# A change to a kernel

A Trainium2 kernel in raw Bass. Each change is traced through the code before it is run; then its result is given, and at the end why.

## The inputs

From the reference program:

~~~python
D_MODEL = 1024
BATCH = 1
SEQ = 512
DEPTH = 1
N_MIXERS = 3
NORM_EPS = 1e-6
RW_HEAD = 64
RW_HEADS = D_MODEL // RW_HEAD
RW_WIDTH = RW_HEADS * RW_HEAD
RW_DECAY_RANK = 64
RW_AAA_RANK = 64
RW_VRES_RANK = 32
RW_GN_EPS = 64e-5
SSD_EXPAND = 2
SSD_WIDTH = SSD_EXPAND * D_MODEL
SSD_HEAD = 64
SSD_HEADS = SSD_WIDTH // SSD_HEAD
SSD_GROUPS = 8
SSD_STATE = 128
SSD_CONV = 4
SSD_CHUNK = 128
SSD_CONV_DIM = SSD_WIDTH + 2 * SSD_GROUPS * SSD_STATE
SB_HEAD = 64
SB_HEADS = D_MODEL // SB_HEAD
SB_WIDTH = SB_HEADS * SB_HEAD
SB_BLOCK = 128
SB_SCALE = 1.0 / math.sqrt(SB_HEAD)
CTX_LEN = 256
GRID_W = 64
F_WIDTH = D_MODEL // 2
F_GROUPS = 4
F_GROUP_DIM = F_WIDTH // F_GROUPS
HEAD_DIM = 64
NA_WIDTH = D_MODEL - F_WIDTH
NA_HEADS = NA_WIDTH // HEAD_DIM
MIX_WIDTH = F_WIDTH + NA_WIDTH
IN_COLS = 2 * F_WIDTH + 4 * NA_WIDTH
WIN_ROWS_MAX = 8
WIN_COLS = 16
EPS = 1e-6
NEG_INF = -1e30
_drawn_inputs = setup_inputs
def setup_inputs(seed=0):
    out = dict(first_inputs(seed))
    for name, value in second_inputs(seed + 1).items():
        if name != "x":
            out[name + "_2"] = value
    return out
def setup_inputs(seed=0):
    import zlib
    import numpy as np
    out = dict(_drawn_inputs(seed))
    spreads = {}
    factors = {'l0_w_up': 5.234,
     'l0_k_k': 3.035,
     'l0_gn_b': 8.0,
     'norm_g_2': 7.303,
     'b_ada_2': 3.648,
     'q_norm_g_2': 8.0,
     'k_norm_g_2': 8.0,
     'rel_bias_2': 46.808}
    for name, (base, spread) in spreads.items():
        noise = np.random.default_rng([zlib.crc32(name.encode()), seed]).standard_normal(out[name].shape)
        drawn = base * np.exp(spread * noise) if base else spread * noise
        out[name] = __import__('jax').numpy.asarray(drawn.astype(out[name].dtype))
    for name, factor in factors.items():
        out[name] = (out[name] * factor).astype(out[name].dtype)
    return out
~~~

## The kernel

This version passes the check below. Parts that the changes do not touch are left out, as marked.

~~~python
import math
from contextlib import ExitStack
import numpy as np
import concourse.bass as bass
from concourse import mybir
T, D, P = 512, 1024, 128
KT, NT = D // P, T // P
PAIRS, HEADS, HD = 8, 16, 64
BLK = 16
LEVELS = 2
CH, NE = 64, T // 64
BATCHES, UNITS = 4, 16
# ... lines 13 to 16 left out
CTX, NAH, GW, GH = 256, 8, 64, 8
# ... lines 18 to 24 left out
CONST = {}
# ... lines 26 to 38 left out
def shape_constants():
# ... lines 40 to 45 left out
        at, w = CONST[name]
# ... lines 47 to 62 left out
    for tile in (0, 1, 3):
        q, k = 16 * tile + cl, 16 * tile - 8 + key
        first = np.clip(q - 8, 0, GW - 16)
# ... lines 66 to 69 left out
    at = np.concatenate([np.arange(GH, GH + 252), np.arange(1, 4), [0]])
    w = 2 * np.pi * (((at % GH * GW + at // GH)[:, None] * np.arange(T // 2 + 1)[None, :]) % T) / T
    dft = np.zeros((T // 2 + P, T))
# ... lines 73 to 75 left out
def rwkv_then_grid_block(nc, x, vecs, consts, dft_t, near, w_in, w_up, a_up, w_out,
# ... lines 77 to 79 left out
    MUL, ADD, SUB, MAX = ALU.mult, ALU.add, ALU.subtract, ALU.max
    stack = ExitStack()
    with stack:
        def sem(name):
            return stack.enter_context(nc.semaphore(name))
        END, SMALL_W = 53208, 652
        arena_byte = (nc.sbuf_base + 31) // 32 * 32
        arena = stack.enter_context(nc.sbuf_tensor("arena", [P, END], f32))
# ... lines 88 to 91 left out
            def take(self, width, parts=P):
                at = self.at
                self.at += width
                assert self.at <= self.end, (self.at, self.end)
                return arena[0:parts, at:at + width]
# ... lines 97 to 100 left out
        WR = [fixed.take(2048) for _ in range(3)]
# ... lines 102 to 107 left out
        def con(name):
            at, w = CONST[name]
            return CON[:, at:at + w]
# ... lines 111 to 138 left out
        U256 = small(4)
# ... lines 140 to 189 left out
        GMG = [arena[:, at:at + 1024].rearrange("p (h c n) -> p h c n", h=2, c=4) for at in (lts_at, lts_at + 1024)] +\
            [GM[g % 4] for g in range(2, GROUPS)]
        MROW = arena[:, ht_at + 2048:ht_at + 2304]
# ... lines 193 to 201 left out
        YT = [yt3[:, 1024 * i:1024 * i + 1024] for i in range(3)] + [arena[:, xi0 + 2048:xi0 + 3072]]
# ... lines 203 to 207 left out
        sa_out, s_out = [SA_BANK[:, a:a + 256].rearrange("p (c n) -> p c n", c=4) for a in (0, 256)]
        dlo = Room(base, base + 16384)
        XNP = dlo.take(KT * PADT).rearrange("p (c t) -> p c t", c=KT)
        MIX = XNP[:, :, 0:T]
# ... lines 212 to 226 stand in the diff
        GATE = gate_flat.rearrange("p (c t) -> p c t", c=8)
        CX = gate_flat[:, 0:2048].rearrange("p (t n) -> p t n", t=2)
        CNT = gate_flat[:, 2048:4096].rearrange("p (c t) -> p c t", c=KT)
        CNJ = gate_flat[:, 2048:3072]
        X1 = arena[:, b0:b0 + 4096].rearrange("p (t n) -> p t n", t=NT)
        dhi = Room(b0 + 4096, END)
        VP = dhi.take(7 * 512).rearrange("p (t n) -> p t n", t=7)
        XNHI, XNLO = [[rounded(f"{n}{c}", at + c * T, T) for c in range(KT)]
# ... lines 235 to 241 stand in the diff
            return bass.AP(a.tensor, a.offset + step * (n - 1), [list(a.ap[0]), [-step, n]])
        BM = dhi.take(3 * NAH * WIN).rearrange("p (v h n) -> p v h n", v=3, h=NAH)
        MXHI, MXLO = [[rounded(f"{n}{c}", (v_at if c < 4 else ut_at + 2048) + 2048 * lo + c % 4 * T, T)
                       for c in range(KT)] for n, lo in (("mix_hi", 0), ("mix_lo", 1))]
        W2LO = [rounded(f"w_out2_lo{i}", wr_at + 2048 * i, 2048) for i in range(3)]
        pr = dhi.at
        w2hi = [rounded(f"w_out2_hi{i}", at, 2048) for i, at in enumerate((pr, pr + 2048, b0 + 4096))]
# ... lines 249 to 255 stand in the diff
        PB = [datt.take(512) for _ in range(4)]
        PT = [datt.take(512) for _ in range(4)]
        RGATE = GX[:, 0:512].rearrange("p (c n) -> p c n", c=4)
        RSUM = GX[:, 512:1024]
        FIN = DROOT[1]
        bank_full = [sem(f"bank_full{b}") for b in range(8)]
        bank_free = [sem(f"bank_free{b}") for b in range(8)]
        weights_here = [sem(f"weights_here{s}") for s in range(3)]
        consts_rest = sem("consts_rest")
        consts_here, ups_here, x_again, ctx_here, rel_here, wx_here = [
            sem(n) for n in ("consts_here", "ups_here", "x_again", "ctx_here", "rel_here", "wx_here")]
        x_here = [sem(f"x_here{t}") for t in range(NT)]
        out_stored = [sem(f"out_stored{i}") for i in range(4)]
        act_steps, dve_steps, pool_steps = sem("act_steps"), sem("dve_steps"), sem("pool_steps")
        k_inverse, k_spread = sem("k_inverse"), sem("k_spread")
        x_summed, x_rooted, dx_ready, low_scaled = [sem(n) for n in ("x_summed", "x_rooted", "dx_ready", "low_scaled")]
        x_squared, x_scaled, mixed = sem("x_squared"), sem("x_scaled"), sem("mixed")
        k_scaled, k_squared = sem("k_scaled"), sem("k_squared")
        csum_ready, decays_ready, kmod_ready, rk_ready, kappa_ready, bonus_done = [
# ... lines 275 to 280 stand in the diff
            sem(n) for n in ("weights_rounded", "weights_split", "mix_rough", "mix_rounded")]
        vectors_ready, gate_tanh, c_tanh = [sem(n) for n in ("vectors_ready", "gate_tanh", "c_tanh")]
        y_zeroed, ab_ready, inverted, expanded = [sem(n) for n in ("y_zeroed", "ab_ready", "inverted", "expanded")]
        inv_out = [sem(f"inv_out{b}") for b in range(2)]
        lt_back = [sem(f"lt_back{b}") for b in range(2)]
        lt_out = [sem(f"lt_out{i}") for i in range(2)]
        inv_back = [sem(f"inv_back{b}") for b in range(2)]
        mods_block, pv_done, sums_inverted = sem("mods_block"), sem("pv_done"), sem("sums_inverted")
        sums_spread = sem("sums_spread")
        mods_copied = sem("mods_copied")
        z_ready, y_ready, x_grown, x_added = [[sem(f"{n}{l}") for l in range(LEVELS)] for n in
                                              ("z_ready", "y_ready", "x_grown", "x_added")]
        rhs_ready, values_made, rhs_copied, sa_ready, sa_copied, v_beside, y_made, s_made, s_updated, y_copied = [
            sem(n) for n in ("rhs_ready", "values_made", "rhs_copied", "sa_ready", "sa_copied", "v_beside", "y_made", "s_made",
                             "s_updated", "y_copied")]
        centred, gn_squared, gn_sums, gn_root, y_normed, bv_ready, y_gated = [
            sem(n) for n in ("centred", "gn_squared", "gn_sums", "gn_root", "y_normed", "bv_ready", "y_gated")]
        n2_root, cn_root, cn_ready, xn_ready, mods_ready, pads_ready, gdiag_ready = [
            sem(n) for n in ("n2_root", "cn_root", "cn_ready", "xn_ready", "mods_ready", "pads_ready", "gdiag_ready")]
        qk_squared, qk_done = sem("qk_squared"), sem("qk_done")
        gate2_tanh, bm_ready, masked, out_ready, folded, sines_out = [
            sem(n) for n in ("gate2_tanh", "bm_ready", "masked", "out_ready", "folded", "sines_out")]
        def cols(w, a, n):
            return w.rearrange("(k p) n -> p k n", p=P)[:, :, a:a + n], w.shape[0] // P, n
        stream = [cols(w_in, 4 * D, P)]
        for first in (D, 0):
# ... lines 307 to 321 left out
        def block_view(n):
            _, k, w = stream[n]
            return WR[n % 3][:, 0:k * w].rearrange("p (k n) -> p k n", k=k)
        class Steps:
            def __init__(self, eng, s):
                self.eng, self.s, self.n = eng, s, 0
            def did(self, ins):
                ins.then_inc(self.s, 1)
                self.n += 1
            def wait(self):
                self.eng.wait_ge(self.s, self.n)
            def own(self, ins):
                self.did(ins)
                self.wait()
        where, uses = {}, [0] * 8
        block_key = {}
        def arrived(eng, key):
            b, n = where[key]
            eng.wait_ge(bank_full[b], n)
            return banks[b]
        def free(ins, key):
            ins.then_inc(bank_free[where[key][0]], 1)
        def stored(eng, key):
            b, n = where[key]
            eng.wait_ge(bank_free[b], n)
# ... lines 347 to 369 left out
        def _(pe):
            mm = nc.tensor.matmul
            taken = [0]
            def weights():
                n = taken[0]
                taken[0] += 1
                pe.wait_ge(weights_here[n % 3], 16 * (n // 3 + 1))
                return block_view(n)
# ... lines 378 to 384 left out
            def next_bank(key, n=6):
                turn[0] = (turn[0] + 1) % n
                return out_bank(key, turn[0])
            def full(ins, key):
                ins.then_inc(bank_full[where[key][0]], 1)
                block_key[taken[0] - 1] = key
            def split_weights():
                if taken[0] in SPLIT_A:
                    pe.wait_ge(weights_split, SPLIT_A.index(taken[0]) + 1)
                else:
                    pe.wait_ge(weights_split_d, SPLIT_D.index(taken[0]) + 1)
# ... lines 396 to 398 left out
            def split_product(o, w_lo, w_hi, x_lo, x_hi, k):
                wk = slice(k * P, (k + 1) * P)
# ... lines 401 to 403 left out
            def accumulate(o, lhs, rhs, n=KT):
                for k in range(n):
                    last = mm(o, lhs(k), rhs(k), start=(k == 0), stop=(k == n - 1))
                return last
# ... lines 408 to 463 left out
            def first_l(c):
                pe.wait_ge(ab_ready, c + 1)
                o = [next_bank(("lt", c, h)) for h in range(2)]
                for j in range(NT):
                    at = slice(j * P, (j + 1) * P)
                    for h in range(2):
                        last = mm(o[h][:, at], AB[side[h], c, at], AR[side[h], 0, c, at], start=True, stop=True,
                                  skip_group_check=True)
# ... lines 472 to 521 left out
            def off_product(g, l):
# ... lines 523 to 530 left out
                for i in range(4):
                    for h in range(2):
                        last = mm(z_out[l][side[h], i, :], GMG[g][side[h], h, i, 0:CH],
                                  halves(XSG[g][side[h], 0, i, :], BLK << l, 0), start=True, stop=True,
                                  skip_group_check=True)
# ... lines 536 to 539 left out
            def grow(g, l):
                pe.wait_ge(y_ready[l], g + 1)
                for i in range(4):
                    for h in range(2):
                        xt, y = XSG[g][side[h], 1, i, :], YL[side[h], l, i, :]
                        if l < LEVELS - 1:
                            mm(corners[l][0][side[h], i, :], xt, halves(y, BLK << l, 0), start=True, stop=True,
                               skip_group_check=True)
                        last = mm(corners[l][1][side[h], i, :], y, halves(xt, BLK << l, 1), start=True, stop=True,
                                  skip_group_check=True)
                last.then_inc(x_grown[l], 1)
            def rhs_values(g, i):
# ... lines 552 to 554 left out
                for h in range(2):
                    k = side[1 - h]
                    last = mm(rhs_out[side[h], i, :], GMG[g][k, h, i, 0:CH],
                              VC[k, e, (4 * hb + i) * HD:(4 * hb + i + 1) * HD], start=(i == 0), stop=(e == 0),
                              skip_group_check=True)
# ... lines 560 to 625 left out
            def turn_mods(n):
                pe.wait_ge(mods_copied, n + 1)
                for h in range(2):
                    at = 256 + 4 * n + 2 * h
                    last = mm(banks[MODS_BANK][:, at:at + 2], MROW[:, h * P:(h + 1) * P], con("pick"), start=True, stop=True,
                              skip_group_check=True)
                if n == 11:
                    last.then_inc(bank_full[MODS_BANK], 1)
            def turn_y(j, piece):
# ... lines 635 to 641 left out
                for a in range(2):
                    for e in range(2):
                        first = (h * 512 + e * 256 if src is YT[j] else e * 512 + h * 256) + a * P
# ... lines 645 to 788 left out
            def project_v(nb):
                w = weights()
                for b3 in range(3):
                    o = next_bank(("vv", nb, b3))
                    for i, t in enumerate(V_TILES[2 * b3:2 * b3 + 2]):
                        oi = o[:, i * 256:(i + 1) * 256]
# ... lines 795 to 810 left out
            def beside(p):
                for m in range(p * A_PAIR, (p + 1) * A_PAIR):
# ... lines 813 to 818 left out
                    slot = (taken[0] - 1) % 3
# ... lines 820 to 824 left out
            def scores(p):
# ... lines 826 to 831 left out
                for i in range(2):
                    mm(o[i][:, 0:WIN], q[i], KTP[rows[i], c, qt * P:qt * P + WIN], start=True, stop=True,
                       skip_group_check=True)
# ... lines 835 to 843 left out
            def take_values(p):
# ... lines 845 to 853 left out
                for i in range(4):
                    t = qt + i if i < 2 else 3 + i
                    for h in range(2):
                        last = mm(o[HD * h:HD * h + HD, c * P:(c + 1) * P], VP[:, t, (2 * c + h) * HD:(2 * c + h + 1) * HD],
                                  PT[(2 * p + h) % 4][:, i * P:(i + 1) * P], start=(i == 0), stop=(i == 3),
                                  skip_group_check=True)
# ... lines 860 to 866 left out
            for p in range(PU + 2):
# ... lines 868 to 871 left out
                    turn_probs(2 * p - 1)
                if p >= 2:
                    take_values(p - 2)
                if p < PU:
# ... lines 876 to 937 stand in the diff
            def fetch_inverse(b):
                sp.wait_ge(inv_out[b], 16)
                for q in range(2):
                    for s in range(2):
                        for h in range(2):
                            first = (4 * b + 2 * q + s) * P * BLK * BLK + h * 2 * T * BLK
                            src = bass.AP(inv_dram.tensor, first, [[BLK, CH], [CH * BLK, 2 * NE], [1, BLK]])
# ... lines 945 to 949 left out
            for n, (src, k, w) in enumerate(stream):
# ... lines 951 to 960 left out
                sp.dma_start(block_view(n), src).then_inc(weights_here[n % 3], 16)
# ... lines 962 to 969 left out
                if n == 46:
                    sp.dma_start(NEAR, near).then_inc(rel_here, 16)
                    for cl in range(16):
                        src = bass.AP(rel_bias.tensor, RBPAD + 7 - cl, [[31, GH], [RB + 2 * RBPAD, NAH], [1, RBW]])
                        sp.dma_start(REL[cl * GH:(cl + 1) * GH, :], src).then_inc(rel_here, 16)
            for i in range(8):
                nb, th = divmod(i, 2)
# ... lines 977 to 982 left out
        def _(act):
# ... lines 984 to 986 left out
            first = CONST["eps"][0] + CONST["eps"][1]
            act.dma_start(CON[:, 0:first], consts[:, 0:first]).then_inc(consts_here, 16)
# ... lines 989 to 995 left out
            act.dma_start(CON[:, first:], consts[:, first:]).then_inc(consts_rest, 16)
            act.wait_ge(consts_here, 32)
            act.wait_ge(x_summed, 2)
            own.wait()
            A(rstd, ssq, ACT.Sqrt, bias=eps, scale=1.0 / D).then_inc(x_squared, 1)
            act.wait_ge(x_rooted, 1)
            for t in (2, 3):
                act.wait_ge(x_here[t], 16)
                A(V[:, t, :], V[:, t, :], ACT.Copy, scale=rstd[:, t:t + 1]).then_inc(x_scaled, 1)
# ... lines 1005 to 1008 left out
            def round_weights(i):
                n = (SPLIT_A + SPLIT_D)[i]
                act.wait_ge(weights_here[n % 3], 16 * (n // 3 + 1))
                A(WHI[n % 3][:, :], WR[n % 3][:, 0:1024], ACT.Copy).then_inc(weights_rounded, 1)
            def round_mix(m, c):
                act.wait_ge(mix_rough, KT * nth_split[m] + c + 1)
                A(XHI[m][c][:, :], MIXES[m][:, c, :], ACT.Copy).then_inc(mix_rounded, 1)
# ... lines 1016 to 1122 left out
            def copy_rhs(g):
                act.wait_ge(rhs_ready, g + 1)
                A(RH, rhs_out, ACT.Copy).then_inc(rhs_copied, 1)
            def copy_sa(g):
                act.wait_ge(sa_ready, g + 1)
                for h in range(2):
                    A(SAV[side[h], g % 2, :, h, :], sa_out[side[h]], ACT.Copy).then_inc(sa_copied, 1)
            def copy_y(g):
# ... lines 1131 to 1133 left out
                A(YT[e // 2][:, at:at + 256].rearrange("p (c n) -> p c n", c=4), y_out, ACT.Copy).then_inc(y_copied, 1)
            def copy_mods(g, k):
                n = MODS_BY[g].get(k, 12)
                if n < 12:
                    act.wait_ge(mods_block, n + 1)
                    A(MROW, banks[MODS_BANK][:, 0:256], ACT.Copy).then_inc(mods_copied, 1)
# ... lines 1140 to 1144 left out
            def root_y(j):
                act.wait_ge(gn_sums, j + 1)
                A(GST[:, 128 + 16 * j:144 + 16 * j], GST[:, 64 + 16 * j:80 + 16 * j], ACT.Sqrt, bias=gn_eps,
                  scale=1.0 / HD).then_inc(gn_root, 1)
# ... lines 1149 to 1233 left out
            def round_xn():
                stored(act, ("xT", 3, 1))
                for c in range(KT):
                    A(XNHI[c][:, :], XNP[:, c, HD:HD + T], ACT.Copy).then_inc(xn_rounded, 1)
# ... lines 1238 to 1256 left out
            def take_beside(i):
                name, c = BESIDE[i]
                o = arrived(act, (name, c))
                if name == "f":
                    if c:
                        act.wait_ge(folded, c)
                    free(A(FIN, o[:, :], ACT.Copy), (name, c))
                else:
                    A(GATE[:, c, :], o[:, :], ACT.Tanh, scale=0.5).then_inc(gate2_tanh, 1)
            for p in range(PU + 1):
# ... lines 1267 to 1270 left out
                for n in (2 * p, 2 * p + 1):
# ... lines 1272 to 1274 left out
                    free(A(PB[n % 4][:, WIN:512], banks[where["s", n][0]][:, WIN:512], ACT.Exp, bias=nm,
# ... lines 1276 to 1278 left out
            def round_mx(c):
                A(MXHI[c][:, :], MIX[:, c, :], ACT.Copy).then_inc(mx_rounded, 1)
            def round_w2(i):
                n = len(stream) - 4 + i
# ... lines 1283 to 1299 stand in the diff
            round_w2(2)
            arrived(act, ("z", 0, 1))
            round_w2(3)
        @block.vector
        def _(dve):
            TT, TS, STT = nc.vector.tensor_tensor, nc.vector.tensor_scalar, nc.vector.scalar_tensor_tensor
            own = Steps(dve, dve_steps)
            own.did(nc.vector.memset(CST, 0.0))
            own.did(nc.vector.memset(SILC, 0.0))
            own.did(nc.vector.memset(HT[:, :, 0:1], 0.0))
            for t in (1, 3):
                dve.wait_ge(x_here[t], 16)
                x2 = V[:, t, :].rearrange("p (a b) -> p a b", a=2)
                nc.vector.tensor_tensor_reduce(out=XI[1][:, 2 * t:2 * t + 2, :], in0=x2, in1=x2, scale=1.0, scalar=0.0,
                                               op0=MUL, op1=ADD, accum_out=ssq[:, t:t + 1]).then_inc(x_summed, 1)
            dve.wait_ge(consts_here, 32)
            own.did(TS(HVEC, VECS[:, VEC["w0"]:VEC["w0"] + 2 * KT], 0.5, None, MUL))
            own.did(TS(HKA, VECS[:, VEC["k_a"]:VEC["k_a"] + KT], 0.5, None, MUL))
            TS(NKA, VECS[:, VEC["k_a"]:VEC["k_a"] + KT], -0.5, 1.0, MUL, ADD).then_inc(vectors_ready, 1)
# ... lines 1319 to 1327 left out
            def split_mix(m, c):
                dve.wait_ge(mix_rounded, KT * nth_split[m] + c + 1)
                TT(XLO[m][c][:, :], MIXES[m][:, c, :], XHI[m][c][:, :].bitcast(f32), SUB).then_inc(mixed, 1)
            own.wait()
            for c in range(KT + 2):
                if c < KT:
                    stored(dve, ("hT", c))
                    TT(DX[:, c, :], HT[:, c, 0:T], HT[:, c, 1:T + 1], SUB).then_inc(dx_ready, 1)
# ... lines 1336 to 1367 left out
            def solve(b, part):
                xo = XO[b][:, :, 0]
                if part == 0:
# ... lines 1371 to 1373 left out
                    own.wait()
# ... lines 1375 to 1381 left out
            for c in range(KT):
# ... lines 1383 to 1391 left out
                TT(csum, csum, MID[:, 0:NE].unsqueeze(2).broadcast_to([P, NE, CH]), SUB).then_inc(csum_ready, 1)
# ... lines 1393 to 1403 left out
                STT(a8, a8, -1.0, E1[:, :, 0:CH], MUL, MUL).then_inc(ab_ready, 1)
# ... lines 1405 to 1459 left out
            def centre(j):
# ... lines 1461 to 1463 left out
                TT(heads_of(YT[j]), heads_of(YT[j]), bc(stat(0, j)), SUB).then_inc(centred, 1)
            def finish_y(j, h):
# ... lines 1466 to 1470 left out
                STT(y, y, 0.5, GT[:, 4 * h:4 * h + 4, j * P:(j + 1) * P], MUL, MUL).then_inc(y_gated, 1)
# ... lines 1472 to 1482 left out
            def sum_y(j):
                dve.wait_ge(gn_squared, j + 1)
                nc.vector.tensor_reduce(stat(1, j), heads_of(SQ), AX.X, ADD).then_inc(gn_sums, 1)
# ... lines 1486 to 1559 left out
            for i, key in enumerate(ITEMS):
                n = CTX if key[0] == "ck" else T
                if i == 4:
                    for c in range(KT):
                        dve.wait_ge(xn_rounded, c + 1)
                        TT(XNLO[c][:, :], XNP[:, c, HD:HD + T], XNHI[c][:, :].bitcast(f32), SUB).then_inc(xn_split, 1)
# ... lines 1566 to 1572 left out
                free(TS(head_dst(i), arrived(dve, key)[:, 0:n], g, None, MUL), key)
# ... lines 1574 to 1576 left out
            def gate_beside(i):
                c = BESIDE[i][1]
                dve.wait_ge(gate2_tanh, i + 1)
                free(STT(GATE[:, c, :], GATE[:, c, :], 1.0, arrived(dve, ("g2", c))[:, :], ADD, MUL), ("g2", c))
            def fold(i):
# ... lines 1582 to 1584 left out
                for at, first, last in ((0, GH, GH + 251), (252, 1, 3)):
                    n = last - first + 1
                    mirror = T + GH - 1 - last if at == 0 else GH - last
                    a, b = o[:, first:first + n], turned_round(o[:, mirror:mirror + n])
                    TT(UE[:, c, at:at + n], a, b, ADD)
# ... lines 1590 to 1602 stand in the diff
                if n >= 4:
                    arrived(dve, ("pt", n - 4))
                if n >= 4:
                    stored(dve, ("s", n - 4))
                m = MXN[:, 2 * (n % 4):2 * (n % 4) + 1]
                m2 = MXN[:, 2 * (n % 4) + 1:2 * (n % 4) + 2]
                own.own(nc.vector.tensor_reduce(m, o[:, WIN:512], AX.X, MAX))
                own.own(nc.vector.tensor_tensor_reduce(
                    out=PB[n % 4][:, 0:WIN], in0=o[:, 0:WIN], in1=BM[:, (0, 1, 1, 2)[qt], h, :], scale=1.0, scalar=m,
                    op0=ADD, op1=MAX, accum_out=m2))
                TS(MXN2[:, n % 4:n % 4 + 1], m2, -1.0, None, MUL).then_inc(masked, 1)
            def copy_turned_probs(n):
# ... lines 1615 to 1621 left out
                free(nc.vector.tensor_copy(PT[n % 4], o[:, :]), ("pt", n))
# ... lines 1623 to 1646 left out
            own.did(nc.vector.memset(UO[:, :, 255:256], 0.0))
            dve.wait_ge(bm_ready, 1)
            for p in range(PU + 3):
# ... lines 1650 to 1660 left out
                    gate_out(p // 4 - 1)
                if 1 <= p < PU + 1:
                    copy_turned_probs(2 * p - 2)
                    copy_turned_probs(2 * p - 1)
# ... lines 1665 to 1672 stand in the diff
            def split_mx(c):
                dve.wait_ge(mx_rounded, 4 + c + 1)
# ... lines 1675 to 1683 stand in the diff
            for h in range(2):
                free(nc.vector.tensor_copy(GX[:, 512 * h:512 * h + 512], arrived(dve, ("gx", h))[:, :]), ("gx", h))
            for i in range(8):
                nb, th = divmod(i, 2)
# ... lines 1688 to 1690 left out
                o = arrived(dve, ("z", nb, th)).rearrange("p (j n) -> p j n", j=2)
                if i >= 4:
                    dve.wait_ge(out_stored[i % 4], 16)
                free(TT(OUTB[i % 4], o, GX[:, nb * 256:(nb + 1) * 256].unsqueeze(1).broadcast_to([P, 2, 256]), MUL),
                     ("z", nb, th))
        @block.gpsimd
        def _(pool):
            TT, TS = nc.gpsimd.tensor_tensor, nc.gpsimd.tensor_scalar
            own = Steps(pool, pool_steps)
            def split_w(i):
                n = SPLIT_A[i]
                pool.wait_ge(weights_rounded, i + 1)
                TT(WLO[n % 3][:, :], WR[n % 3][:, 0:1024], WHI[n % 3][:, :].bitcast(f32), SUB)\
                    .then_inc(weights_split, 1)
            pool.wait_ge(consts_here, 32)
            pool.wait_ge(weights_here[0], 16)
            for m in range(2):
                at = slice(64 * m, 64 * m + 64)
                mu = VECS[:, VEC["mu_" + "wa"[m]]:VEC["mu_" + "wa"[m]] + KT].unsqueeze(2).broadcast_to([P, KT, 64])
                TT(WMU[:, :, at], block_view(0)[:, :, at], mu, MUL).then_inc(low_scaled, 1)
# ... lines 1711 to 1740 left out
            def bonus_v(j):
                pool.wait_ge(y_made, DONE_BY[j])
                v = V[:, j, :].rearrange("p (h n) -> p h n", n=HD)
                TT(v, v, BON[:, 16 * j:16 * j + 16].unsqueeze(2).broadcast_to([P, HEADS, HD]), MUL).then_inc(bv_ready, 1)
# ... lines 1745 to 1762 left out
            own.did(nc.gpsimd.memset(VP[:, 0:5:4, :], 0.0))
            nc.gpsimd.memset(KTP[:, :, HD + T:PADT], 0.0).then_inc(pads_ready, 1)
            pool.wait_ge(rel_here, 16 * 17)
            near_v = NEAR.rearrange("p (v a b) -> p v a b", v=3, b=GH)
            for v in range(3):
                for h in range(NAH):
                    r = REL[:, h * RBW:h * RBW + 1]
                    bias = bass.AP(r.tensor, r.offset + 7 * 31, [list(r.ap[0]), [1, 32], [-31, GH]])
                    ins = TT(BM[:, v, h, :].rearrange("p (a b) -> p a b", b=GH), bias, near_v[:, v], ADD)
                    if (v, h) != (2, NAH - 1):
                        own.did(ins)
            ins.then_inc(bm_ready, 1)
            def split_w2(i):
                slot = (len(stream) - 4 + i) % 3
                pool.wait_ge(w2_rounded, i + 1)
                TT(W2LO[slot][:, :], WR[slot], W2HI[i][:, :].bitcast(f32), SUB).then_inc(w2_split, 1)
            def spread_sums(qt):
                pool.wait_ge(sums_inverted, qt + 1)
                if qt:
                    arrived(pool, ("rsum", qt - 1))
                s = SUMS[:, 8 + 8 * qt:16 + 8 * qt].unsqueeze(2).broadcast_to([P, NAH, HD])
# ... lines 1784 to 1793 stand in the diff
                if i == 2:
                    split_w2(3)
                stored(pool, ("z", nb, th))
                at = slice(nb * 256, (nb + 1) * 256)
                TT(OUTB[i % 4], OUTB[i % 4], X1[:, 2 * th:2 * th + 2, at], ADD).then_inc(out_ready, 1)
_OUT = (1, T, D)
def kernel(**inputs):
    import concourse.bacc as bacc
    from concourse.bass_utils import run_bass_kernel_spmd as run
    g = {k: np.ascontiguousarray(v) for k, v in inputs.items()}
    f = np.float32
    def rows(a):
        return a.reshape(-1, P).T
    mu = g["l0_mu"]
    values = np.arange(D).reshape(PAIRS, 2, HD).transpose(1, 0, 2).reshape(-1)
    mixed = np.arange(D).reshape(PAIRS // 2, 2, 2, HD)[:, :, ::-1].transpose(0, 2, 1, 3).reshape(-1)
    w_in1, w_out1 = g["l0_w_in"].copy(), g["l0_w_out"][mixed]
    w_in1[:, 2 * D:3 * D] = g["l0_w_in"][:, 2 * D + values]
    w_in1[:, 3 * D:4 * D] = g["l0_w_in"][:, 3 * D + mixed]
    parts = [rows(g["l0_norm"])] + [rows(mu[i]) for i in range(6)]
    parts += [rows(g["l0_" + n]) for n in ("w0", "a0", "k_k", "k_a", "r_k")]
    parts += [rows(g["l0_" + n][mixed]) for n in ("gn_w", "gn_b")]
# ... lines 1816 to 1827 stand in the diff
    arrays = {k: np.ascontiguousarray(v) for k, v in arrays.items()}
    nc = bacc.Bacc("TRN2", target_bir_lowering=False, num_devices=1)
    args = [nc.dram_tensor(k, v.shape, mybir.dt.from_np(v.dtype), kind="ExternalInput").ap()
            for k, v in arrays.items()]
# ... lines 1832 to 1836 left out
    return r.results[0]["out"].reshape(_OUT)
~~~

## The check

Each version is built for the chip and then run in the instruction-level simulator with its race detector on. The run must end, and the outputs must be finite and agree with the reference within bounds. A version can fail by a data race, a semaphore race, a deadlock, NaN or inf, wrong values, a read of memory that it has not written, or a refusal by the build. The simulator fills memory that was never written with NaN and refuses most reads of bytes that still belong to an earlier tile.

## Change 1, to the kernel above

~~~diff
--- before.py
+++ after.py
@@ -212,15 +212,22 @@
         xn_at = dlo.at
         xn_flat = dlo.take(4096)
         XN = xn_flat.rearrange("p (t n) -> p t n", t=NT)
-        UC = xn_flat[:, 0:2048].rearrange("p (s t n) -> p s t n", s=2, t=2)
-        UCS = xn_flat[0:1, 2048:2560]
-        SINES = xn_flat[:, 2560:3584].rearrange("p (g n) -> p g n", g=4)
+        UC = xn_flat[:, 0:1024].rearrange("p (s t n) -> p s t n", s=2, t=2)
+        UCN = xn_flat[:, 1024:1032].rearrange("p (t g) -> p t g", t=2)
+        UCS = xn_flat[0:1, 1032:1292]
+        W4O = xn_flat[:, 2048:3072].rearrange("p (k n) -> p k n", k=2)
+        W4N = xn_flat[HD:HD + 4, 3072:3584]
+        YN = xn_flat[HD:HD + 4, 3584:3584 + T // 2 + 1]
         OUTB = [xn_flat[:, 512 * i:512 * i + 512].rearrange("p (j n) -> p j n", j=2) for i in range(4)]
         xr_at = dlo.at
         XR = arena[:, xr_at:xr_at + 4096].rearrange("p (t n) -> p t n", t=NT)
         WX = arena[:, xr_at + 4096:xr_at + 6144].rearrange("p (k n) -> p k n", k=KT)
-        QT = dlo.take(2048).rearrange("p (c t) -> p c t", c=4)
+        qt_flat = dlo.take(2048)
+        QT = qt_flat.rearrange("p (c t) -> p c t", c=4)
+        SINES = qt_flat[:, 0:1024].rearrange("p (n t) -> p n t", n=4)
+        YW = qt_flat[:, 1024:2048].rearrange("p (k t) -> p k t", k=2)
         CK = dlo.take(1024).rearrange("p (c t) -> p c t", c=4)
+        kt_at = dlo.at
         KTP = dlo.take(4 * PADT).rearrange("p (c t) -> p c t", c=4)
         GX = dlo.take(1024)
         gate_flat = HT_[:, 0:4096]
@@ -235,7 +242,7 @@
                       for n, at in (("xn_hi", xn_at), ("xn_lo", v_at))]
         ut_at = dhi.at
         yf_flat = dhi.take(2048)
-        YF = yf_flat.rearrange("p (c t) -> p c t", c=4)
+        FO = yf_flat.rearrange("p (c t) -> p c t", c=4)
         UE, UO = [yf_flat[:, 1024 * i:1024 * i + 1024].rearrange("p (c t) -> p c t", c=4) for i in range(2)]
         def turned_round(a):
             (step, n), = a.ap[1:]
@@ -249,7 +256,7 @@
         W2HI = w2hi + w2hi[:1]
         REL = dhi.take(NAH * RBW)
         NEAR = dhi.take(3 * WIN)
-        GDIAG = [xn_flat[:, 512 * i:512 * i + 512] for i in range(2)]
+        GDIAG = [arena[:, kt_at + 512 * i:kt_at + 512 * i + 512] for i in range(2)]
         DTMP = [dhi.take(512) for _ in range(2)]
         DROOT = [GX[:, 0:512], dlo.take(512)]
         datt = Room(pr, END)
@@ -275,6 +282,7 @@
             sem(n) for n in ("csum_ready", "decays_ready", "kmod_ready", "rk_ready", "kappa_ready",
                              "bonus_done")]
         xn_rounded, xn_split, weights_split_d = sem("xn_rounded"), sem("xn_split"), sem("weights_split_d")
+        w4_ready, w4n_ready, fo_mixed = sem("w4_ready"), sem("w4n_ready"), sem("fo_mixed")
         mx_rounded, mx_split, mx_split_d, w2_rounded, w2_split = [
             sem(n) for n in ("mx_rounded", "mx_split", "mx_split_d", "w2_rounded", "w2_split")]
         weights_rounded, weights_split, mix_rough, mix_rounded = [
@@ -876,62 +884,94 @@
                     beside(p)
                 if p >= 5 and p % 4 == 1:
                     turn_sums(p // 4 - 1)
-            cos128, sin128 = con("dft128")[:, 0:P], con("dft128")[:, P:2 * P]
+            cosines, sines = con("dft128")[:, 0:HD + 1], con("dft128")[:, P:P + HD]
             pe.wait_ge(folded, 4)
             for t in range(2):
-                for i, (u, wave) in enumerate(((UE, cos128), (UO, sin128))):
+                for i, (u, wave, n) in enumerate(((UE, cosines, HD + 1), (UO, sines, HD))):
                     o = next_bank(("uc", i, t))
                     for g in range(4):
-                        last = mm(o[:, g * P:(g + 1) * P], u[:, g, t * P:(t + 1) * P], wave, start=True, stop=True)
+                        last = mm(o[:, g * n:(g + 1) * n], u[:, g, t * P:(t + 1) * P], wave, start=True, stop=True,
+                                  skip_group_check=True)
                     last.then_inc(bank_full[where["uc", i, t][0]], 1)
             o = next_bank("uc256")
             for g in range(4):
-                last = mm(o[0:1, g * P:(g + 1) * P], U256[:, g:g + 1], cos128, start=True, stop=True)
+                last = mm(o[0:1, g * (HD + 1):(g + 1) * (HD + 1)], U256[:, g:g + 1], cosines, start=True, stop=True,
+                          skip_group_check=True)
             last.then_inc(bank_full[where["uc256"][0]], 1)
             dft = weights()
             half = T // 2 + 1
-            for g in range(4):
-                o = next_bank(("yf", g))
-                at = slice(g * P, (g + 1) * P)
+            def waves(p):
+                o = next_bank(("yf", p))
+                at = slice(p * P, (p + 1) * P)
                 for t in range(2):
                     stored(pe, ("uc", 0, t))
-                    mm(o[:, 0:half], UC[:, 0, t, at], dft[:, t, 0:half], start=(t == 0), stop=False)
+                    mm(o[:, 0:half], UC[:, 0, t, at], dft[:, t, 0:half], start=(t == 0), stop=False, skip_group_check=True)
                 stored(pe, "uc256")
-                mm(o[:, 0:half], UCS[:, at], dft[0:1, 2, 0:half], start=False, stop=True)
+                mm(o[:, 0:half], UCS[:, at], dft[0:1, 2, 0:half], start=False, stop=True, skip_group_check=True)
                 for t in range(2):
                     stored(pe, ("uc", 1, t))
-                    last = mm(o[:, half:T], UC[:, 1, t, at], dft[:, t, half:T], start=(t == 0), stop=(t == 1))
-                full(last, ("yf", g))
-            w = weights()
+                    last = mm(o[:, half:T], UC[:, 1, t, at], dft[:, t, half:T], start=(t == 0), stop=(t == 1),
+                              skip_group_check=True)
+                full(last, ("yf", p))
+            def middle_wave():
+                o = next_bank(("yf", 2))[HD:HD + 4, 0:half]
+                for t in range(2):
+                    mm(o, UCN[:, t, :], dft[:, t, 0:half], start=(t == 0), stop=False, skip_group_check=True)
+                full(mm(o, UCS[:, 2 * P:2 * P + 4], dft[0:1, 2, 0:half], start=False, stop=True, skip_group_check=True),
+                     ("yf", 2))
+            waves(0)
+            middle_wave()
+            waves(1)
+            w4 = weights()
+            pe.wait_ge(w4_ready, 1)
+            pe.wait_ge(w4n_ready, 1)
             for n in range(4):
                 o = next_bank(("fo", n))
-                for k in range(4):
-                    stored(pe, ("yf", k))
-                full(accumulate(o[:, :], lambda k: w[:, k, n * P:(n + 1) * P], lambda k: YF[:, k, :], 4), ("fo", n))
+                at = slice(n * P, (n + 1) * P)
+                for p in range(2):
+                    stored(pe, ("yf", p))
+                    mm(o[:, 0:half], w4[:, p, at], YW[:, p, 0:half], start=(p == 0), stop=(p == 1), skip_group_check=True)
+                    last = mm(o[:, half:T], W4O[:, p, at], YW[:, p, half:T], start=False, stop=(p == 1),
+                              skip_group_check=True)
+                    if p == 0:
+                        stored(pe, ("yf", 2))
+                        mm(o[:, 0:half], W4N[:, at], YN, start=False, stop=False, skip_group_check=True)
+                full(last, ("fo", n))
             for h in range(2):
                 pe.wait_ge(gdiag_ready, h + 1)
                 o = next_bank(("gx", h))
                 full_ins = mm(o[:, :], con("ones"), GDIAG[h], start=True, stop=True)
                 full_ins.then_inc(bank_full[where["gx", h][0]], 1)
-            for nb in range(4):
+            def mixed_rows(oi, nb, slot, at, ks, first):
+                for k in ks:
+                    wk = slice(k * 256, (k + 1) * 256)
+                    mm(oi, MXHI[k][:, at], W2HI[nb][:, wk], start=(first and k == 4), stop=False, skip_group_check=True)
+                    mm(oi, MXHI[k][:, at], W2LO[slot][:, wk], start=False, stop=False, skip_group_check=True)
+                    last = mm(oi, MXLO[k][:, at], W2HI[nb][:, wk], start=False, stop=(k == 3), skip_group_check=True)
+                return last
+            weights()
+            slot = (taken[0] - 1) % 3
+            pe.wait_ge(mx_split, 4)
+            pe.wait_ge(w2_split, 1)
+            first_z = [next_bank(("z", 0, th)) for th in range(2)]
+            for ks in ((4, 5, 6, 7), (0, 1, 2, 3)):
+                for th in range(2):
+                    for i in range(2):
+                        at = slice((2 * th + i) * P, (2 * th + i + 1) * P)
+                        if ks[0] == 0 and th == 0 and i == 0:
+                            pe.wait_ge(mx_split_d, 4)
+                        last = mixed_rows(first_z[th][:, i * 256:(i + 1) * 256], 0, slot, at, ks, i == 0)
+                    if ks[0] == 0:
+                        full(last, ("z", 0, th))
+            for nb in range(1, 4):
                 weights()
                 slot = (taken[0] - 1) % 3
+                pe.wait_ge(w2_split, nb + 1)
                 for th in range(2):
                     o = next_bank(("z", nb, th))
-                    if nb == 0 and th == 0:
-                        pe.wait_ge(mx_split, 4)
-                    if th == 0:
-                        pe.wait_ge(w2_split, nb + 1)
                     for i in range(2):
                         at = slice((2 * th + i) * P, (2 * th + i + 1) * P)
-                        for k in (4, 5, 6, 7, 0, 1, 2, 3):
-                            if (nb, th, i) == (0, 0, 0) and k < 4:
-                                pe.wait_ge(mx_split_d, k + 1)
-                            wk = slice(k * 256, (k + 1) * 256)
-                            oi = o[:, i * 256:(i + 1) * 256]
-                            mm(oi, MXHI[k][:, at], W2HI[nb][:, wk], start=(k == 4), stop=False)
-                            mm(oi, MXHI[k][:, at], W2LO[slot][:, wk], start=False, stop=False)
-                            last = mm(oi, MXLO[k][:, at], W2HI[nb][:, wk], start=False, stop=(k == 3))
+                        last = mixed_rows(o[:, i * 256:(i + 1) * 256], nb, slot, at, (4, 5, 6, 7, 0, 1, 2, 3), True)
                     full(last, ("z", nb, th))
         @block.sync
         def _(sp):
@@ -1283,17 +1323,30 @@
                 act.wait_ge(weights_here[n % 3], 16 * (n // 3 + 1))
                 A(W2HI[i][:, :], WR[n % 3], ACT.Copy).then_inc(w2_rounded, 1)
             for t in range(2):
-                for i in range(2):
-                    free(A(UC[:, i, t, :], arrived(act, ("uc", i, t))[:, :], ACT.Copy), ("uc", i, t))
-            free(A(UCS, arrived(act, "uc256")[0:1, :], ACT.Copy), "uc256")
-            for g in range(4):
-                A(SINES[:, g, 1:T // 2], arrived(act, ("yf", g))[:, T // 2 + 1:T], ACT.Copy).then_inc(sines_out, 1)
+                o = arrived(act, ("uc", 0, t))[:, 0:4 * (HD + 1)].rearrange("p (g k) -> p g k", k=HD + 1)
+                A(UC[:, 0, t, :].rearrange("p (g k) -> p g k", k=HD), o[:, :, 0:HD], ACT.Copy)
+                free(A(UCN[:, t, :], o[:, :, HD], ACT.Copy), ("uc", 0, t))
+                free(A(UC[:, 1, t, :], arrived(act, ("uc", 1, t))[:, 0:4 * HD], ACT.Copy), ("uc", 1, t))
+            o = arrived(act, "uc256")[0:1, 0:4 * (HD + 1)].rearrange("p (g k) -> p g k", k=HD + 1)
+            A(UCS[:, 0:4 * HD].rearrange("p (g k) -> p g k", k=HD), o[:, :, 0:HD], ACT.Copy)
+            free(A(UCS[:, 4 * HD:4 * HD + 4], o[:, :, HD], ACT.Copy), "uc256")
+            n = len(stream) - 6
+            act.wait_ge(weights_here[n % 3], 16 * (n // 3 + 1))
+            A(W4N, WR[n % 3][HD:HD + 4, 2 * T:3 * T], ACT.Copy).then_inc(w4n_ready, 1)
+            round_w2(0)
+            free(A(YW[:, 0, :], arrived(act, ("yf", 0))[:, :], ACT.Copy), ("yf", 0))
+            free(A(YN, arrived(act, ("yf", 2))[HD:HD + 4, 0:T // 2 + 1], ACT.Copy), ("yf", 2))
+            free(A(YW[:, 1, :], arrived(act, ("yf", 1))[:, :], ACT.Copy), ("yf", 1))
             stored(act, ("at", 3))
             for c in range(4, KT):
                 round_mx(c)
-            round_w2(0)
+            def copy_sines(c):
+                A(SINES[:, c, 1:T // 2], arrived(act, ("fo", c))[:, T // 2 + 1:T], ACT.Copy).then_inc(sines_out, 1)
+            copy_sines(0)
             for c in range(4):
-                stored(act, ("fo", c))
+                if c < 3:
+                    copy_sines(c + 1)
+                act.wait_ge(fo_mixed, c + 1)
                 round_mx(c)
                 if c == 1:
                     round_w2(1)
@@ -1590,13 +1643,15 @@
                     TT(UO[:, c, at:at + n], a, b, SUB)
                 nc.vector.tensor_copy(UE[:, c, 255:256], o[:, 0:1])
                 nc.vector.tensor_copy(U256[:, c:c + 1], o[:, 4:5]).then_inc(folded, 1)
-            def spread_waves(g):
-                dve.wait_ge(sines_out, g + 1)
-                o = arrived(dve, ("yf", g))
-                a, b = o[:, 1:T // 2], SINES[:, g, 1:T // 2]
-                TT(YF[:, g, 1:T // 2], a, b, ADD)
-                TT(turned_round(YF[:, g, T // 2 + 1:T]), a, b, SUB)
-                free(nc.vector.tensor_copy(YF[:, g, 0:T // 2 + 1:T // 2], o[:, 0:T // 2 + 1:T // 2]), ("yf", g))
+            def spread_waves(c):
+                dve.wait_ge(sines_out, c + 1)
+                o = arrived(dve, ("fo", c))
+                a, b = o[:, 1:T // 2], SINES[:, c, 1:T // 2]
+                own.did(TT(FO[:, c, 1:T // 2], a, b, ADD))
+                own.did(TT(turned_round(FO[:, c, T // 2 + 1:T]), a, b, SUB))
+                free(nc.vector.tensor_copy(FO[:, c, 0:T // 2 + 1:T // 2], o[:, 0:T // 2 + 1:T // 2]), ("fo", c))
+                own.wait()
+                stored(dve, ("fo", c))
             def mask_scores(n):
                 qt, h = divmod(n, NAH)
                 o = arrived(dve, ("s", n))
@@ -1665,8 +1720,11 @@
                 for i in beside_at(p + 1, begins):
                     if i >= 2:
                         split_w(8 + i)
-            for g in range(4):
-                spread_waves(g)
+            n = len(stream) - 5
+            dve.wait_ge(weights_here[n % 3], 16 * (n // 3 + 1))
+            w4 = block_view(n)
+            own.did(TT(W4O, w4[:, 0:2, :], w4[:, 2:4, :], SUB))
+            TT(w4[:, 0:2, :], w4[:, 0:2, :], w4[:, 2:4, :], ADD).then_inc(w4_ready, 1)
             for h in range(2):
                 TT(GDIAG[h].rearrange("p (c n) -> p c n", c=4), ident.unsqueeze(1).broadcast_to([P, 4, P]),
                    MODS[:, 16 + 4 * h:20 + 4 * h, 0:1].broadcast_to([P, 4, P]), MUL).then_inc(gdiag_ready, 1)
@@ -1675,9 +1733,9 @@
                 TT(MXLO[c][:, :], MIX[:, c, :], MXHI[c][:, :].bitcast(f32), SUB).then_inc(mx_split_d, 1)
             for n in range(4):
                 stored(dve, ("g2", n))
-                o = arrived(dve, ("fo", n)).rearrange("p (r col) -> p r col", r=GH)
-                free(STT(MIX[:, n, :].rearrange("p (r col) -> p r col", r=GH), o, 0.5,
-                         GATE[:, n, :].rearrange("p (col r) -> p r col", r=GH), MUL, MUL), ("fo", n))
+                spread_waves(n)
+                STT(MIX[:, n, :].rearrange("p (r col) -> p r col", r=GH), FO[:, n, :].rearrange("p (r col) -> p r col", r=GH),
+                    0.5, GATE[:, n, :].rearrange("p (col r) -> p r col", r=GH), MUL, MUL).then_inc(fo_mixed, 1)
                 if n:
                     split_mx(n - 1)
             split_mx(3)
@@ -1784,10 +1842,11 @@
                 nc.gpsimd.tensor_copy(RSUM.rearrange("p (h n) -> p h n", h=NAH), s).then_inc(sums_spread, 1)
             for qt in range(NT):
                 spread_sums(qt)
+            split_w2(0)
             for i in range(4):
                 pool.wait_ge(mx_rounded, i + 1)
                 TT(MXLO[4 + i][:, :], MIX[:, 4 + i, :], MXHI[4 + i][:, :].bitcast(f32), SUB).then_inc(mx_split, 1)
-            for i in range(3):
+            for i in range(1, 3):
                 split_w2(i)
             for i in range(8):
                 nb, th = divmod(i, 2)
@@ -1816,12 +1875,16 @@
     parts += [rows(g["c_2"]), rows(g["c_ctx_2"]), rows(g["norm_g_2"]), rows(g["b_ada_2"][0])]
     parts += [np.tile(g["q_norm_g_2"][0], 2)[:, None], np.tile(g["k_norm_g_2"][0], 2)[:, None]]
     consts, dft_t, near = shape_constants()
+    four = g["w_four_2"][0].reshape(4, P, -1)
+    mirrored = np.concatenate([np.zeros_like(four[:, 0:1]), four[:, :HD:-1]], 1)
+    four_rows = np.concatenate([four[:, 0:HD].reshape(2 * P, -1), mirrored.reshape(2 * P, -1)], 0)
+    dft_t[T // 2 + HD:T // 2 + HD + 4] = four[:, HD]
     arrays = {
         "x": g["x"][0], "vecs": np.concatenate(parts, 1), "consts": consts, "dft_t": dft_t,
         "near": near,
         "w_in": w_in1, "w_up": g["l0_w_up"], "a_up": g["l0_a_up"], "w_out": w_out1,
         "ctx_x": g["ctx_2"][0], "w_ada": g["w_ada_2"][0],
-        "w_in2": g["w_in_2"][0], "w_four": g["w_four_2"][0],
+        "w_in2": g["w_in_2"][0], "w_four": four_rows,
         "rel_bias": np.pad(g["rel_bias_2"][0][:, ::-1].reshape(NAH, RB), ((0, 0), (RBPAD, RBPAD))),
         "w_out2": g["w_out_2"][0],
     }
~~~

### Trace

1. Diff, in order.
   - Arena views: UC shrinks to 1024 columns. UCN, UCS, W4O, W4N and YN lie in `xn_flat`. SINES and YW lie over QT, GDIAG over KTP, and FO over UE/UO.
   - Semaphores: `w4_ready`, `w4n_ready`, `fo_mixed`.
   - PE: 65 cosine and 64 sine columns; `waves(0)`, `middle_wave`, `waves(1)`; a split `fo` product; the first two z banks interleaved.
   - ACT: new copies, W4N taken from the dft slot, `round_w2(0)` earlier, sines taken from `fo`.
   - DVE: sum and difference of w_four; `spread_waves` on `fo`.
   - Pool: `split_w2(0)` earlier.
   - Host: `four_rows`, and four rows inside `dft_t`.

2. Is the algebra right? `four[:, :HD:-1]` gives rows 127..65, which is 63 rows, plus one zero row: 64. Row j of the mirrored part is row 128-j. Cosines are even and take the sum; sines are odd and take `W4O`, the difference. Row 0 meets the zero row, and the sine of 0 is zero. Row 64 goes through W4N for cosines only. `four_rows` has 256 + 256 = 512 rows. Group 2p+e sits at partitions 64e.. of tile p, the same order as UC columns p*128... The arithmetic agrees.

3. Do the shapes agree? UC is 2*2*256 = 1024 columns, UCN takes 1024:1032 and UCS 1032:1292. W4O takes 2048:3072, W4N 3072:3584 and YN 3584:3841, all inside 4096. A bank holds 4*65 = 260 columns. Cosines fill 0:257 and sines 257:512, which is 255 columns, matching `SINES[:, c, 1:256]`. W4N and YN both start at partition 64, and `middle_wave` writes partitions 64:68. `UCS[:, 256:260]` and dft row 256 both start at partition 0. These are legal.

4. PSUM bits in `fo`: the first cosine matmul has start=True and clears the whole bank's bits. The sine columns then come with start=False and overwrite, since their bits are clear; the Trainium skill's PSUM page states both rules. p=1 and W4N add. In `waves` the sine start comes after the cosine group is complete. In first_z, (k=4, i=0) clears; i=1 has start=False and overwrites its own columns; k=0..3 then add. No partial sum is lost.

5. Who still reads the bytes taken over?
   - FO over UE/UO: written after `fo` arrived, hence after all uc matmuls.
   - YW and SINES over QT: written after yf and fo, which PE issues after the last scores. PSUM writes land in issue order on that engine.
   - GDIAG over KTP: DVE has already consumed the last scores.
   - W4O over XNHI[4..5]: the last beside products reach DVE through `fold` or `gate_beside`; their calls in the loop are partly left out.
   - OUTB is columns 0:2048, clear of W4O.
   - `W2HI[0]` over PB: ACT has received uc, so the earlier turns are done.

6. Do banks and waits close? From uc(0,0) as relative bank 0: uc256 is 4, yf0 is 5, yf2 is 0, yf1 is 1, fo0..fo3 are 2,3,4,5, gx are 0,1, z(0,0) is 2 and z(0,1) is 3. Each earlier user is freed: uc and yf by ACT, fo by DVE. ACT runs `copy_sines(0)`, `copy_sines(1)`, then waits for fo_mixed 1. DVE needs sines_out 1, then mixes, then needs sines_out 2, already given. `split_mx(0)` waits mx_rounded 5, given by round_mx(0). At c=3 ACT copies nothing and waits for fo_mixed 4. No cycle is visible. DVE reads a fo bank only after ACT's sine read has incremented, so these two engines do not collide there.

7. Does `round_w2(0)` starve? Block L-4 (L = `len(stream)`) needs block L-7's slot, whose matmuls precede the uc products. Pool's `split_w2(0)` needs w2_rounded 1, which is ACT's next product after W4N. `round_w2(3)` rewrites `W2HI[0]` only after z(0,1) is full, the last matmul of block L-4 in the new order.

8. Weight slots. Block L-6 (dft) is in slot (L-6)%3, and block L-3 (second block of w_out2) reloads the same slot. A reload must follow every read of the old block. PE's reads end with `full(last, ("yf", 1))`, and `full` records `block_key[taken[0] - 1] = key`, so block_key[L-6] = ("yf", 1).

9. There is now a second reader of that slot: `A(W4N, WR[n % 3][HD:HD + 4, 2 * T:3 * T], ACT.Copy).then_inc(w4n_ready, 1)` with n = L-6. Who waits for it? Only PE, with `pe.wait_ge(w4n_ready, 1)`, placed after `waves(1)` and after `w4 = weights()`. The increment on ("yf", 1) is issued before that wait.

10. Could something earlier order it? `waves(1)` needs `stored` of the four uc banks and uc256, all freed by ACT before the W4N copy. Its output bank 1 needs only uc(1,0) free. So uc256 can be freed, PE can run waves(0), middle_wave and waves(1) to completion, and ACT may not yet have finished or even started the copy. Nothing makes yf1 full imply W4N read.

11. Does the load wait on ACT? The SP wait lines before `sp.dma_start(block_view(n), src)` are left out. They are unchanged by the diff, and `w4n_ready` is a new name, so SP cannot wait on it. The key recorded by `full` marks the end of PE's reads, which served while PE was the last reader of the slot. A wait on bank_free of yf1 would cover the copy, since ACT frees yf1 later; the printed lines show no such wait. Block L-3 is 8*256 = 2048 columns on 128 partitions, so it overwrites partitions 64:68, columns 1024:1536, exactly the bytes read.

12. The w_four block: DVE rewrites it in place, yet PE waits `w4_ready` before its fo products, and the reload of that slot follows ("fo", 3). That one is ordered, which sets off the dft slot.

13. Weighing: algebra, accumulation bits, banks and lifetimes close. What stays open is ACT's read of W4N from the dft slot against the DMA of block L-3, ordered only if the hidden SP wait is on the bank's release. Going by the recorded key, the forecast is a data race in SBUF, found by the detector whatever the timing.

Verdict before the run: it fails with a data race (chance of passing: 38 in 100).

### Result

The version failed with a data race.

~~~text
RaceCondition: Single-core race (core 0)
WRITE(arena) without proper synchronization with prior op READ(arena) which is Activation instruction #572, but this WRITE is only synchronized with Activation instructions through #571. The current op is SDMA packets on HWDGE queue of SP (qSPDynamicHW) engines 0,1,2,3,4,5,6,7,8,9,10,11,12,13,14,15 (#113 on engine 0).
Prior Instruction I-7124 : ACT Activation wait:S[weights_here2]>=368 out=[dt.float32@arena_set+3422136:[[53208, 4], [1, 512]]] in=[dt.float32@arena_set+3410432:[[53208, 4], [1, 512]], 0, 1, 0] func=ActivationFunctionType.Copy  update:S[w4n_ready]++1
Current Instruction I-6019 :  SP DMACopy wait:S[bank_full4]>=58 out=[dt.float32@arena_set+4096:[[53208, 128], [256, 8], [1, 256]]] in=[dt.float32@w_out2_set+256:[[1024, 128], [131072, 8], [1, 256]]] queue=qSPDynamicHW mode=Copy oob_is_err=True cce_op=AluOpType.bypass single_packet=False ant_dge_precooked=True  update:S[weights_here2]+=16
~~~

## Trying a fix

Steps 9 to 11 found it. I-7124, Activation #572, is the W4N copy that updates `w4n_ready`. I-6019 is the reload through `weights_here2`; its own wait, `bank_full4` >= 58, is likely the ("yf", 1) count, which orders Activation only through #571.

~~~diff
--- before.py
+++ after.py
@@ -922,8 +922,8 @@
             waves(0)
             middle_wave()
+            pe.wait_ge(w4n_ready, 1)
             waves(1)
             w4 = weights()
             pe.wait_ge(w4_ready, 1)
-            pe.wait_ge(w4n_ready, 1)
             for n in range(4):
                 o = next_bank(("fo", n))
~~~

PE now waits for the W4N copy before it issues the matmul whose increment fills ("yf", 1), so the reload that waits for that increment follows the copy. ACT reaches the copy after the uc frees, without needing any yf bank, so no wait cycle arises. The later fo products remain covered by the earlier wait on PE. The main risk is a second fault or a value error that the first race hid, since the run stopped early. Chance of passing: 85 in 100.

The patched version passed the check.

The run confirms that waiting for `w4n_ready` before `waves(1)` removes the race and that no second fault follows it in the check; the patched version was not run on a chip. The patch cures the fault and keeps the whole change. It gives up the overlap of the W4N copy with `waves(1)`. The wait could also stand inside `waves(1)`, before its last matmul, which alone signals `("yf", 1)`.

## Why change 1 failed

The rule that decides the case is that a reload must follow every reader of the slot, and it comes from the code and the message. Before the change PE alone read the dft block here, so the signal after its last product covered every read.

A chip could be harmed: the Trainium skill's DMA page says that any semaphore wait happens on the issuing sequencer before dispatch, and this one left ACT's read uncovered, so w_out2 data could enter W4N.

The trace in hindsight. The forecast before the run was right, by the real cause. Steps 8 to 11 decided it, and they hold. The recount agrees: L = 74, blocks 68 and 71 in slot 2, relative bank 1 for `("yf", 1)`, columns 1024:1536 on partitions 64:68.

Step 11 rested on left-out SP lines and was inferred from `block_key`; the message shows a wait on a `bank_full` semaphore, not on a bank's release. Step 5 left the beside calls open; the patched version keeps those lines and the same overlays, so the check found no fault there.

To carry over. When a change lets another engine read a weight slot whose reload waits for one engine's last product, check that the new read is ordered before the reload, either before that product's signal or through a further wait at the reload, not merely before a later use of the copied data.
